# A change to a kernel

A Trainium2 kernel in raw Bass. Each change is traced through the code before it is run; then its result is given, and at the end why.

## The inputs

From the reference program:

~~~python
D_MODEL = 1024
BATCH = 1
SEQ = 256
DEPTH = 2
N_MIXERS = 4
EPS = 1e-6
Q_BLOCK = 128
CHUNK = 128
MLA_HEADS = 8
MLA_NOPE = 128
MLA_ROPE = 64
MLA_V = 128
MLA_Q_LORA = 384
MLA_KV_LORA = 256
ROPE_THETA = 10000.0
DIFF_HEADS = 8
DIFF_HD = D_MODEL // (2 * DIFF_HEADS)
MLSTM_HEADS = 8
MLSTM_QK = D_MODEL // 2 // MLSTM_HEADS
MLSTM_V = D_MODEL // MLSTM_HEADS
RET_HEADS = D_MODEL // 256
RET_QK = 256
RET_V = 2 * D_MODEL // RET_HEADS
FFN_HIDDEN = 2816
CONV_W = 3
DEPTH_2 = 1
HEAD_DIM = 64
MOBA_HEADS = 8
MOBA_BLOCK = 256
MOBA_TOPK = 3
DSA_HEADS = 8
DSA_MAX_TOPK = 256
IDX_HEADS = 8
IDX_DIM = 64
N_GROUPS = 4
EXPERTS_PER_GROUP = 8
N_EXPERTS = N_GROUPS * EXPERTS_PER_GROUP
EXPERT_TOPK = 2
EXPERT_FF = 512
DISPATCH_BLOCK = 256
Q_CHUNK = 128
RMS_EPS = 1e-6
NEG = -1e30
MOBA_WIDTH = MOBA_HEADS * HEAD_DIM
DSA_WIDTH = DSA_HEADS * HEAD_DIM
IDX_SCALE = (IDX_HEADS * IDX_DIM) ** -0.5
IN_COLS = sum(IN_SIZES)
SPLIT_POINTS = tuple(int(v) for v in np.cumsum(IN_SIZES)[:-1])
def setup_inputs(seed=0):
    out = dict(first_inputs(seed))
    for name, value in second_inputs(seed + 1).items():
        if name != "x":
            out[name + "_2"] = value
    return out
def setup_inputs(seed=0):
    import zlib
    import numpy as np
    out = dict(_drawn_inputs(seed))
    spreads = {}
    factors = {'ffn_conv_b': 3.262,
     'diff_subln_g': 3.859,
     'g_mix_2': 4.96,
     'g_ffn_2': 4.033,
     'b_group_2': 8.0,
     'b_expert_2': 8.0,
     'g_final_2': 2.836}
    for name, (base, spread) in spreads.items():
        noise = np.random.default_rng([zlib.crc32(name.encode()), seed]).standard_normal(out[name].shape)
        drawn = base * np.exp(spread * noise) if base else spread * noise
        out[name] = __import__('jax').numpy.asarray(drawn.astype(out[name].dtype))
    for name, factor in factors.items():
        out[name] = (out[name] * factor).astype(out[name].dtype)
    return out
~~~

## The kernel

This version passes the check below. Parts that the changes do not touch are left out, as marked.

~~~python
from contextlib import ExitStack
import numpy as np
import concourse.bass as bass
from concourse import mybir
F32 = mybir.dt.float32
F32R = mybir.dt.float32r
I32 = mybir.dt.int32
ALU = mybir.AluOpType
ACT = mybir.ActivationFunctionType
AX = mybir.AxisListType.X
P = 128
S = 256
NT = S // P
D = 1024
KT = D // P
EPS = 1e-6
# ... lines 17 to 20 left out
DH = 8
HD = 64
HD_SCALE = float(HD) ** -0.5
F = 2816
FT = F // P
FM = FT // 2
# ... lines 27 to 34 left out
PIECE = 2048
# ... lines 36 to 39 left out
C_ID, C_TRI, C_ONE, C_ZERO, C_IOTA = 0, 128, 256, 384, 512
# ... lines 41 to 44 left out
C_END = C_SIN + NT * HD
# ... lines 46 to 78 left out
    G, g = {}, 0
# ... lines 80 to 92 left out
        G[name] = g
        g += n
    W, w = {}, 0
# ... lines 96 to 101 left out
        W[name] = w
        w += n
    return G, W
def build(nc, A, cst, out):
    G, W = plan()
    ctx = ExitStack()
    with ctx:
        def sb(name, shape, dt=F32):
            return ctx.enter_context(nc.sbuf_tensor(name, shape, dt))
        def sem(name):
            return ctx.enter_context(nc.semaphore(name))
        bank = [ctx.enter_context(nc.psum_tensor(f"bank{b}", [P, 512], F32)) for b in range(8)]
# ... lines 114 to 118 left out
        cs = sb("cs", [P, C_END])
# ... lines 120 to 122 left out
        gpre, gpost = sb("gpre", [P, D]), sb("gpost", [P, D])
# ... lines 124 to 127 left out
        xn = sb("xn", [P, NT, D])
        xh, xl = sb("xh", [P, KT, S], F32R), sb("xl", [P, KT, S], F32R)
        hh, hl = sb("hh", [P, 4, S], F32R), sb("hl", [P, 4, S], F32R)
        st = sb("st", [P, 64])
        att = sb("att", [P, 4, 2, 2, 2])
        room = sb("room", [P, 11648])
        def view(at, n):
            return room[:, at:at + n]
        def r3(ap, **k):
            return ap.rearrange("p (a b) -> p a b", **k)
        qT, kT = r3(view(0, 2048), b=S), r3(view(2048, 2048), b=S)
        vtok = r3(view(4096, 2048), b=D)
        otok = r3(view(6144, 2048), b=D)
# ... lines 141 to 148 left out
        def prob(hd, j, maps, t, k0=0, n=S):
# ... lines 150 to 176 left out
        xT = r3(view(8192, 2048), b=S)
        flag = sb("flag", [P, 1], I32)
        wi, top8 = sb("wi", [P, NT, 8]), sb("top8", [P, NT, 8])
        ss_o, rs_o = sb("ss_o", [P, 16]), sb("rs_o", [P, 16])
# ... lines 181 to 187 left out
        bank_full = [sem(f"bank_full{b}") for b in range(8)]
        bank_moved = [sem(f"bank_moved{b}") for b in range(8)]
        arrived = [sem(f"arrived{b}") for b in range(RING)]
        chunks_used = sem("chunks_used")
        piece_here = [sem(f"piece_here{b}") for b in range(RING)]
        high_ready, low_ready, pieces_used = sem("high_ready"), sem("low_ready"), sem("pieces_used")
        x_high = sem("x_high")
        gpre_here, gpost_here = sem("gpre_here"), sem("gpost_here")
        s_const, s_rows, s_x, s_gains, s_mla = (
            sem(n) for n in ("s_const", "s_rows", "s_x", "s_gains", "s_mla"))
        vec = sem("vec")
        h_ready, h_squares = sem("h_ready"), sem("h_squares")
        xn_ready = sem("xn_ready")
        down_squares, down_ready = sem("down_squares"), sem("down_ready")
        roped = sem("roped")
        post_squares = sem("post_squares")
        neg_max, exped, probs = sem("neg_max"), sem("exped"), sem("probs")
        o_ready, scored, mixed_ready = sem("o_ready"), sem("scored"), sem("mixed_ready")
        lam_dots, lam_exps = sem("lam_dots"), sem("lam_exps")
        up_full, centre, conv_done = sem("up_full"), sem("centre"), sem("conv_done")
        conv_step, g_squared, g_inner, tanhed, g_half, hid_high, hid_ready = (
            sem(n) for n in ("conv_step", "g_squared", "g_inner", "tanhed", "g_half", "hid_high", "hid_ready"))
        params_set, ffn_full = sem("params_set"), sem("ffn_full")
        logits_max, logits_exp, mask_ready, flag_ready = (
            sem(n) for n in ("logits_max", "logits_exp", "mask_ready", "flag_ready"))
        sel_ready, selg_ready, xg_full, xg_ready, h1_full, h3_full, silu_ready, hidden_ready = (
            sem(n) for n in ("sel_ready", "selg_ready", "xg_full", "xg_ready", "h1_full", "h3_full",
                             "silu_ready", "hidden_ready"))
        hidT_full, hidT_ready, sgT_full, sgT_ready, y_full, y_ready, pos_step, moe_full = (
            sem(n) for n in ("hidT_full", "hidT_ready", "sgT_full", "sgT_ready", "y_full", "y_ready",
                             "pos_step", "moe_full"))
        out_ready, stored = sem("out_ready"), sem("stored")
        def full(eng, g):
            eng.wait_ge(bank_full[g % 8], g // 8 + 1)
        def moved(eng, g):
            eng.wait_ge(bank_moved[g % 8], g // 8 + 1)
# ... lines 224 to 227 left out
        def have(eng, c, turn):
            eng.wait_ge(arrived[c], 32 * turn + 32)
# ... lines 230 to 232 left out
        cos = r3(cs[:, C_COS:C_COS + NT * HD], b=HD)
        sin = r3(cs[:, C_SIN:C_SIN + NT * HD], b=HD)
        WIDTH = [PIECE] * W["end"]
# ... lines 236 to 241 stand in the diff
            def load(p, moves, turn=0):
                if p >= RING:
                    sp.wait_ge(low_ready, p - RING + 1 + RING * turn)
                for dst, src in moves:
                    sp.dma_start(dst, src).then_inc(piece_here[p % RING], 16)
# ... lines 247 to 253 left out
                    p += 1
            def rows_on(dst, src):
# ... lines 256 to 272 stand in the diff
            for l in range(2):
                for w in range(2):
                    rows_on(prow[44 * w:44 * w + 44, 2 * l, :], A["ffn_conv_w"][l, w])
# ... lines 276 to 281 left out
            sp.dma_start(lamp[:, :, :].rearrange("p a b -> p (a b)"),
                         A["diff_lambda"][0].rearrange("a b -> (a b)").partition_broadcast(P)).then_inc(s_gains, 16)
            sp.dma_start(br[:, 0:NG], A["b_group_2"][0].partition_broadcast(P)).then_inc(s_gains, 16)
            sp.dma_start(br[:, NG:], A["b_expert_2"][0].partition_broadcast(P)).then_inc(s_gains, 16)
            sp.dma_start(wr[:, :, 0:NG], A["w_group_2"][0].rearrange("(k p) n -> p k n", p=P)).then_inc(s_gains, 16)
            sp.dma_start(wr[:, :, NG:], A["w_expert_2"][0].rearrange("(k p) n -> p k n", p=P)).then_inc(s_gains, 16)
# ... lines 288 to 342 left out
            def pair(i, turn, first=False):
                for x, (name, k, n) in enumerate([("w1_2", KT, EF), ("w3_2", KT, EF), ("w2_2", 4, D)]):
                    for e in range(2):
# ... lines 346 to 348 left out
                        if not first:
                            sp.wait_ge(chunks_used, c + 1 + (turn - 1) * SLOTS)
                        elif c == 0:
                            sp.wait_ge(low_ready, W["end"])
                        elif c == 3:
                            sp.wait_ge(pieces_used, W["end"])
# ... lines 355 to 361 left out
            sp.wait_ge(flag_ready, 1)
# ... lines 363 to 367 left out
            sp.wait_ge(out_ready, NT)
            sp.dma_start(out[0].rearrange("(t p) d -> p t d", p=P), xn[:, :, :]).then_inc(stored, 16)
            sp.wait_ge(stored, 16)
        @block.gpsimd
        def _(pool):
            def lows(p, n=PIECE, turn=0):
                pool.wait_ge(high_ready, p + 1 + RING * turn)
# ... lines 375 to 389 left out
        def _(pe):
# ... lines 391 to 401 left out
            def product(out_, a, b, start, stop):
                first = pe.matmul(out_, a[0], b[0], start=start, stop=False)
                pe.matmul(out_, a[0], b[1], start=False, stop=False)
                return first, pe.matmul(out_, a[1], b[0], start=False, stop=stop)
            def transposes(g, blocks):
                b = begin(g)
                at = 0
                for n, src in enumerate(blocks):
                    rows, cols = src.shape[0], src.shape[1]
                    ins = pe.transpose(b[0:cols, at:at + rows], src, ident[0:rows, 0:rows])
                    if n == 0 and len(blocks) > 1:
                        behind(ins)
# ... lines 414 to 425 stand in the diff
                for ct in sorted(cols, key=lambda ct: group[ct]):
                    begin(group[ct])
                k0 = 0
                for n, ks in enumerate(k_counts):
                    p = p0 + n
                    pe.wait_ge(low_ready, p + 1)
                    w = parts(p, ks, sum(widths))
                    for ct in sorted(cols, key=lambda ct: group[ct]):
# ... lines 434 to 439 stand in the diff
                                                 k0 + k == 0, n == len(k_counts) - 1 and k == ks - 1)
                            behind(first)
# ... lines 442 to 444 left out
                    k0 += ks
            def by_feature(g, ws, x, kt):
# ... lines 447 to 452 stand in the diff
                end(ins, g)
            def square_out(name, p0, x):
                by_token(G[name], p0, x, [2] * (x[0].shape[1] // 2), [512, 512], order=lambda c, t: 2 * t + c)
            def attention(base, heads, maps, q_of, k_of, values, by_tokens, ready):
                sc, tr, ou, _ = attention_groups(base, heads, maps)
                for g in ready:
                    moved(pe, g)
                for s in range(heads + 3):
                    if s < heads:
                        for j in range(maps):
                            b = begin(sc[s, j])
                            for t in range(NT):
                                qs, ks = q_of(s, j), k_of(s, j)
                                for n in range(len(qs)):
                                    ins = pe.matmul(b[:, t * S:t * S + S], qs[n][:, t * P:t * P + P], ks[n],
                                                    start=n == 0, stop=n == len(qs) - 1)
                                    if t == 0:
                                        behind(ins)
                            end(ins, sc[s, j])
                    if 2 <= s < heads + 2:
                        hd = s - 2
                        pe.wait_ge(probs, att_done[0] + hd + 1)
                        b = begin(tr[hd])
                        for k in range(NT):
                            for t in range(NT):
                                ins = pe.transpose(b[:, k * S + t * P:k * S + t * P + P],
                                                   prob(hd, 0, maps, t, k * P, P), ident)
                        end(ins, tr[hd])
                    if s >= 3:
                        hd = s - 3
                        moved(pe, tr[hd])
                        b = begin(ou[hd])
                        if by_tokens:
                            for t in range(NT):
                                for k in range(NT):
                                    ins = pe.matmul(b[:, t * P:t * P + P], pT[:, hd % 2, k, t * P:t * P + P],
                                                    values(hd, k), start=k == 0, stop=k == NT - 1)
                        else:
                            v = [values(hd, k) for k in range(NT)]
                            m = v[0].shape[1]
                            at = 64 * (hd % 2) if m == 64 else 0
                            for k in range(NT):
                                ins = pe.matmul(b[at:at + m, 0:S], v[k], pT[:, hd % 2, k, :],
                                                start=k == 0, stop=k == NT - 1)
                        end(ins, ou[hd])
                att_done[0] += heads
# ... lines 499 to 502 left out
            X = (xh, xl)
            pe.wait_ge(s_const, 16)
# ... lines 505 to 554 left out
            pe.wait_ge(s_rows, 9 * 16)
# ... lines 556 to 560 left out
            def ffn(l):
                b = W[f"ffn{l}"]
                n0 = l * FT
                def up(p, j, turn=0):
                    pe.wait_ge(low_ready, p + 1 + RING * turn)
# ... lines 566 to 571 stand in the diff
                    ins.then_inc(up_full, 1)
                    owed[0] += 1
                def down(p, j, n, turn=0, start=False, stop=False):
                    pe.wait_ge(low_ready, p + 1 + RING * turn)
                    w = parts(p, 2, D)
                    for x in range(2):
                        pe.wait_ge(hid_ready, n + (n0 + 1 + x))
                        for t in range(NT):
                            for hf in range(2):
                                first, ins = product(bank[4 + 2 * t + hf][:, :],
                                                     [y[:, (j + x) % 4, t * P:t * P + P] for y in (hh, hl)],
# ... lines 583 to 590 stand in the diff
                for m in range(1, 3):
                    up(b + 3 * m - 1, 2 * m)
# ... lines 593 to 603 left out
            for n in range(8):
                pe.wait_ge(low_ready, W["qk"] + n + 1)
# ... lines 606 to 656 left out
            def halves(ap):
# ... lines 658 to 667 left out
            for t in range(NT):
                pe.wait_ge(mixed_ready, t + 1)
                for q in range(2):
                    transposes(G["mix_t"] + 2 * t + q, [siga[:, t, P * k:P * k + P] for k in range(4 * q, 4 * q + 4)])
            for g in range(4):
                moved(pe, G["mix_t"] + g)
# ... lines 674 to 682 stand in the diff
            b = begin(G["pos"])
            tri, one, zero = (cs[:, c:c + P] for c in (C_TRI, C_ONE, C_ZERO))
# ... lines 685 to 776 left out
        def _(act):
            ready = [0]
            def high_of(p, n=PIECE, turn=0):
                act.wait_ge(piece_here[p % RING], 32 * (p // RING + 1) + 32 * turn)
                if p >= PARTS:
                    act.wait_ge(pieces_used, p - PARTS + 1 + RING * turn)
                act.activation(high[:, p % PARTS, 0:n], raw[:, p % RING, 0:n], ACT.Copy).then_inc(high_ready, 1)
            def split(last):
                while ready[0] <= min(last, W["end"] - 1):
                    high_of(ready[0], WIDTH[ready[0]])
                    ready[0] += 1
            def squares(dst, src, junk, done):
                act.activation(junk, src, ACT.Square, accum_out=dst).then_inc(done, 1)
# ... lines 790 to 796 stand in the diff
            def copy(g, dst, src, func=ACT.Copy):
                full(act, g)
                act.activation(dst, src, func).then_inc(bank_moved[g % 8], 1)
# ... lines 800 to 822 stand in the diff
                for s in range(heads + 3):
                    c = s % 2
                    if s < heads:
                        act.wait_ge(neg_max, heads_done[0] + s + 1)
                        if maps == 2 and s >= 2:
                            full(act, tr[s - 2])
                        for j in range(maps):
                            for t in range(NT):
                                src = sc_sb[:, c, j, t, :] if biased else bank[sc[s, 0] % 8][:, t * S:t * S + S]
                                ins = act.activation(prob(s, j, maps, t), src, ACT.Exp,
                                                     bias=att[:, 1, c, j, t:t + 1], scale=scale,
                                                     accum_out=att[:, 2, c, j, t:t + 1])
                                if biased:
                                    ins.then_inc(exped, 1)
                                elif t == NT - 1:
                                    ins.then_inc(bank_moved[sc[s, 0] % 8], 1)
                    if 2 <= s < heads + 2:
                        g = tr[s - 2]
                        copy(g, pT[:, s % 2].rearrange("p k q -> p (k q)"), bank[g % 8][:, :])
# ... lines 842 to 850 stand in the diff
                squares(st[:, 6 + t:7 + t], bank[(G["mla_down"] + t) % 8][:, 0:QL], view(6144 + QL * t, QL), down_squares)
            split(W["uq"] + 1)
            for t in range(NT):
# ... lines 854 to 861 stand in the diff
                copy(g, view(512 * x, 512), bank[g % 8][:, :])
            for n in range(2):
                split(W["ukv"] + n + 2)
# ... lines 865 to 876 left out
            def tile(n, b, par):
                act.wait_ge(up_full, 1 + n)
                for a in range(2):
                    act.activation(fbuf[b][a], bank[b][:, a * S:a * S + S], ACT.Identity,
                                   bias=par(3, a), scale=par(1, a)).then_inc(centre, 1)
                act.wait_ge(conv_done, 1 + n)
                act.activation(fbuf[b][2], fbuf[b][0], ACT.Square, scale=0.044715 ** 0.5).then_inc(g_squared, 1)
                act.wait_ge(g_inner, 1 + n)
                act.activation(fbuf[b][5], fbuf[b][3], ACT.Tanh, scale=(2 / np.pi) ** 0.5).then_inc(tanhed, 1)
            def ffn(l):
                b = W[f"ffn{l}"]
                n0 = l * FT
# ... lines 889 to 918 stand in the diff
                split(W["v"] + 2 * hf + 3)
                for t in range(NT):
# ... lines 921 to 939 stand in the diff
            split(W["qa"] + 3)
            for t in range(NT):
# ... lines 942 to 959 left out
            for a, name, sig in [("a", "moba_att", siga), ("b", "dsa_att", sigb)]:
# ... lines 961 to 965 left out
                split(W["g" + a] + 6)
                def output(g, hd, b):
                    at = 64 * (hd % 2)
# ... lines 969 to 979 stand in the diff
            def pair(n):
                act.wait_ge(h1_full, 1 + n)
# ... lines 982 to 984 left out
                for hf in range(2):
                    act.wait_ge(y_full, 2 * n + (1 + hf))
                    act.activation(ysb[:, 512 * hf:512 * hf + 512], bank[1 + hf][:, :], ACT.Copy).then_inc(y_ready, 1)
# ... lines 988 to 996 left out
        def _(dve):
            steps = [0]
            def link(ins):
                steps[0] += 1
                ins.then_inc(vec, 1)
# ... lines 1002 to 1013 stand in the diff
            def blocks(ap, n):
                return ap[:, 0:n * P].rearrange("p (a b) -> p a b", b=P)
            x_parts = [0]
            def low_part(g, low_, high_, src, scale=None):
                x_parts[0] += 1
                dve.wait_ge(x_high, x_parts[0])
                if scale is None:
                    ins = dve.tensor_tensor(low_, src, high_, ALU.subtract)
# ... lines 1022 to 1062 stand in the diff
                    last = rotations["last"]
                    dve.wait_ge(last, rotations[last.name])
                rotations[done.name] = rotations.get(done.name, 0) + 1
                rotations["last"] = done
                src = bank[g % 8][:, off:off + nh * HD].rearrange("p (h two d) -> p h two d", two=2, d=32)
# ... lines 1068 to 1076 left out
                if dst is None:
                    dve.tensor_tensor(rr[:, t, 0:nh * HD], rt[:, 0, 0:nh * HD], rt[:, 1, 0:nh * HD],
                                      ALU.add).then_inc(roped, 1)
                else:
                    a, b = (rt[:, y, 0:HD].unsqueeze(1).to_broadcast([P, 2, HD]) for y in range(2))
                    dve.tensor_tensor(dst, a, b, ALU.add).then_inc(done, 1)
            exps_done = [0]
            def attention(base, heads, maps, scale, bias=None, output=None):
                sc, tr, ou, _ = attention_groups(base, heads, maps)
                for s in range(heads + 3):
                    if s < heads:
                        c = s % 2
                        for j in range(maps):
                            g = sc[s, j]
                            full(dve, g)
                            src = bank[g % 8][:, :].rearrange("p (t k) -> p t k", t=NT)
                            if bias:
                                ap, factor = bias(s)
                                dve.scalar_tensor_tensor(sc_sb[:, c, j], ap, factor, src, ALU.mult,
                                                         ALU.add).then_inc(bank_moved[g % 8], 1)
                                moved(dve, g)
                                src = sc_sb[:, c, j]
                            link(dve.tensor_reduce(att[:, 0, c, j, :], src, AX, ALU.max))
                        dve.tensor_scalar(att[:, 1, c, 0:maps, :], att[:, 0, c, 0:maps, :], -scale, None,
                                          ALU.mult).then_inc(neg_max, 1)
                    if 1 <= s <= heads:
                        hd, c = s - 1, (s - 1) % 2
                        if bias:
                            exps_done[0] += NT * maps
                            dve.wait_ge(exped, exps_done[0])
                        else:
                            moved(dve, sc[hd, 0])
                        link(dve.reciprocal(att[:, 3, c, 0:maps, :], att[:, 2, c, 0:maps, :]))
                        if maps == 2:
                            link(dve.tensor_scalar(att[:, 3, c, 1, :], att[:, 3, c, 1, :], st[:, 14:15], None, ALU.mult))
                            for t in range(NT):
                                p1 = prob(hd, 1, maps, t)
                                ins = dve.tensor_scalar(p1, p1, att[:, 3, c, 1, t:t + 1], None, ALU.mult)
                            link(ins)
                        for t in range(NT):
                            p0, r0 = prob(hd, 0, maps, t), att[:, 3, c, 0, t:t + 1]
                            if maps == 2:
                                ins = dve.scalar_tensor_tensor(p0, p0, r0, prob(hd, 1, maps, t), ALU.mult, ALU.add)
                            else:
                                ins = dve.tensor_scalar(p0, p0, r0, None, ALU.mult)
# ... lines 1122 to 1129 stand in the diff
            dve.wait_ge(s_mla, 32)
            for t in range(NT):
                dve.scalar_tensor_tensor(cqn[:, t, :], bank[(g + t) % 8][:, 0:QL], st[:, 20 + t:21 + t],
                                         gpost[:, 0:QL], ALU.mult, ALU.mult).then_inc(bank_moved[(g + t) % 8], 1)
            dve.wait_ge(down_squares, 4)
            rsqrt(st[:, 22:24], st[:, 8:10], 2, 1.0 / KVL)
            for t in range(NT):
# ... lines 1137 to 1143 stand in the diff
                dve.tensor_copy(krT[:, t * P:t * P + P], bank[g % 8][:, 2 * P:3 * P])
                x = [y[:, 3:5, t * P:t * P + P] for y in (xl, xh)]
                low_part(g, x[0], x[1], blocks(bank[g % 8], 2))
# ... lines 1147 to 1163 left out
            def tile(n, b, par):
# ... lines 1165 to 1176 left out
                dve.scalar_tensor_tensor(fbuf[b][3], fbuf[b][2], 1.0, x[0], ALU.add, ALU.mult).then_inc(g_inner, 1)
                dve.wait_ge(tanhed, n + 1)
                dve.scalar_tensor_tensor(fbuf[b][2], fbuf[b][5], 1.0, x[0], ALU.add, ALU.mult).then_inc(g_half, 1)
# ... lines 1180 to 1196 left out
            dve.wait_ge(s_gains, 5 * 16)
# ... lines 1198 to 1200 left out
            dve.tensor_reduce(st[:, 10:12], lp, AX, ALU.add).then_inc(lam_dots, 1)
            dve.wait_ge(lam_exps, 1)
            link(dve.tensor_tensor(st[:, 14:15], st[:, 12:13], st[:, 13:14], ALU.subtract))
            link(dve.tensor_scalar(st[:, 14:15], st[:, 14:15], LAM_INIT, -1.0, ALU.add, ALU.mult))
            link(dve.tensor_scalar(st[:, 15:16], subT[:, :], 1.0 - LAM_INIT, None, ALU.mult))
# ... lines 1206 to 1223 stand in the diff
            ffn(1)
            post(3, range(4, 8), None)
            x_transposed("x4", 4)
# ... lines 1227 to 1285 left out
            for g in [*range(G["pa"], G["pa"] + 4), *range(G["pb"], G["pb"] + 4)]:
                moved(dve, g)
# ... lines 1288 to 1294 stand in the diff
                    full(dve, g)
                    x = h[:, t, 512 * hf:512 * hf + 512]
                    dve.tensor_tensor(x, x, bank[g % 8][:, :], ALU.add).then_inc(bank_moved[g % 8], 1)
                moved(dve, G["hyb_o"] + 2 * t + 1)
# ... lines 1299 to 1305 stand in the diff
                g = G["router"] + t
                full(dve, g)
                dve.tensor_tensor(lg[:, t, :], bank[g % 8][:, 0:NG + NE], br[:, :], ALU.add).then_inc(bank_moved[g % 8], 1)
# ... lines 1309 to 1356 left out
            dve.tensor_reduce(st[:, 25:26], bank[g % 8][:, 2 * NE:3 * NE], AX, ALU.max).then_inc(bank_moved[g % 8], 1)
            moved(dve, g)
            dve.tensor_scalar(flag[:, :], st[:, 25:26], CAP + 0.5, None, ALU.is_gt).then_inc(flag_ready, 1)
# ... lines 1360 to 1366 left out
            def take(n):
                dve.wait_ge(xg_full, 1 + n)
                for q in range(2):
                    dve.tensor_copy(XgT[:, 4 * q:4 * q + 4, :], blocks(bank[2 + q], 4)).then_inc(xg_ready, 1)
# ... lines 1371 to 1414 left out
def kernel(**inputs):
# ... lines 1416 to 1424 left out
    cst = nc.dram_tensor("constants", (P, C_END), F32, kind="ExternalInput").ap()
# ... lines 1426 to 1429 left out
~~~

## The check

Each version is built for the chip and then run in the instruction-level simulator with its race detector on. The run must end, and the outputs must be finite and agree with the reference within bounds. A version can fail by a data race, a semaphore race, a deadlock, NaN or inf, wrong values, a read of memory that it has not written, or a refusal by the build. The simulator fills memory that was never written with NaN and refuses most reads of bytes that still belong to an earlier tile.

## Change 1, to the kernel above

~~~diff
--- before.py
+++ after.py
@@ -236,6 +236,9 @@
         for name, widths in [("dq", [5 * QL, 3 * QL]), ("dkv", [6 * (KVL + MR), 2 * (KVL + MR)]),
                              ("uq", [3 * 384] * 4), ("ki", [8 * 72])]:
             WIDTH[W[name]:W[name] + len(widths)] = widths
+        TILES = [(t, 0) for t in range(NT)]
+        TILE_HALVES = [(t, q) for t in range(NT) for q in range(2)]
+        HALVES = [(t, q) for q in range(2) for t in range(NT)]
         block = ctx.enter_context(nc.Block())
         @block.sync
         def _(sp):
@@ -256,17 +259,19 @@
                 sp.dma_start(dst, src.rearrange("(r m) -> r m", m=P)).then_inc(s_rows, 16)
             def pre_gains(n, src):
                 if n:
-                    sp.wait_ge(xn_ready, 2 * n)
+                    sp.wait_ge(xn_ready, 4 * n)
                 sp.dma_start(gpre[:, :], src.partition_broadcast(P)).then_inc(gpre_here, 16)
             def post_gains(n, src):
                 sp.wait_ge(*((h_ready, 2 * n) if n else (down_ready, 2)))
                 sp.dma_start(gpost[:, :], src.partition_broadcast(P)).then_inc(gpost_here, 16)
-            sp.dma_start(h[:, :, :], A["x"][0].rearrange("(t p) d -> p t d", p=P)).then_inc(s_x, 16)
-            sp.dma_start(cs[:, :], cst).then_inc(s_const, 16)
+            for t in range(NT):
+                sp.dma_start(h[:, t, :], A["x"][0, t * P:t * P + P, :]).then_inc(s_x, 16)
             pre_gains(0, A["norm_g"][0, 0])
+            sp.dma_start(cs[:, C_ID:C_ID + P], cst[:, C_ID:C_ID + P]).then_inc(s_const, 16)
             two = [(0, 4, 0, 512), (4, 4, 0, 512)]
             weights(W["dq"], A["mla_w_dq"][0], [(0, 5, 0, QL), (5, 3, 0, QL)])
             weights(W["dkv"], A["mla_w_dkv"][0], [(0, 6, 0, KVL + MR), (6, 2, 0, KVL + MR)])
+            sp.dma_start(cs[:, P:], cst[:, P:]).then_inc(s_const, 16)
             sp.dma_start(gpost[:, 0:QL], A["mla_q_norm_g"][0].partition_broadcast(P)).then_inc(s_mla, 16)
             sp.dma_start(gpost[:, QL:QL + KVL], A["mla_kv_norm_g"][0].partition_broadcast(P)).then_inc(s_mla, 16)
             weights(W["uq"], A["mla_w_uq"][0], [(0, 3, 384 * n, 384) for n in range(4)])
@@ -414,12 +419,18 @@
                     at += rows
                 end(ins, g)
             def x_transposed(name, site):
-                for t in range(NT):
-                    pe.wait_ge(xn_ready, 2 * site + t + 1)
-                    for q in range(2):
-                        transposes(G[name] + 2 * t + q, [xn[:, t, P * k:P * k + P] for k in range(4 * q, 4 * q + 4)])
-                for g in range(4):
-                    moved(pe, G[name] + g)
+                for q in range(2):
+                    for t in range(NT):
+                        pe.wait_ge(xn_ready, 4 * site + 2 * q + t + 1)
+                        transposes(G[name] + 2 * q + t, [xn[:, t, P * k:P * k + P] for k in range(4 * q, 4 * q + 4)])
+                for t in range(NT):
+                    moved(pe, G[name] + t)
+                late.extend([G[name] + 2, G[name] + 3])
+            late = []
+            def k_tile(k):
+                if k == 4:
+                    while late:
+                        moved(pe, late.pop(0))
             def by_token(g0, p0, x, k_counts, widths, order=None):
                 cols = [(c, t) for c in range(len(widths)) for t in range(NT)]
                 group = {ct: g0 + (order(*ct) if order else n) for n, ct in enumerate(cols)}
@@ -434,6 +445,7 @@
                         c, t = ct
                         at = sum(widths[:c])
                         for k in range(ks):
+                            k_tile(k0 + k)
                             first, ins = product(bank[group[ct] % 8][:, 0:widths[c]],
                                                  [y[:, k0 + k, t * P:t * P + P] for y in x],
                                                  [y[:, k, at:at + widths[c]] for y in w],
@@ -447,6 +459,7 @@
                 b = begin(g)
                 for n, w in enumerate(ws):
                     for k in range(kt):
+                        k_tile(k)
                         first, ins = product(b[:, n * S:n * S + S], [y[:, k] for y in w], [y[:, k, :] for y in x],
                                              k == 0, k == kt - 1)
                         behind(first)
@@ -566,6 +579,7 @@
                     w = [y[:, p % PARTS, :].rearrange("p (k a n) -> p k a n", a=2, n=P) for y in (high, low)]
                     for a in range(2):
                         for k in range(KT):
+                            k_tile(k)
                             first, ins = product(bank[j % 4][:, a * S:a * S + S], [y[:, k, a, :] for y in w],
                                                  [y[:, k, :] for y in X], k == 0, k == KT - 1)
                             behind(first)
@@ -583,8 +597,8 @@
                                                      [y[:, x, 512 * hf:512 * hf + 512] for y in w],
                                                      start and x == 0, stop and x == 1)
                                 behind(first)
-                    if stop:
-                        ins.then_inc(ffn_full, 1)
+                                if stop and x == 1:
+                                    ins.then_inc(ffn_full, 1)
                     owed[0] += 1
                 up(b, 0)
                 up(b + 1, 1)
@@ -674,9 +688,11 @@
             square_out("hyb_o", W["wout"], X)
             x_transposed("x5", 5)
             pe.wait_ge(s_gains, 16 * 5)
+            pe.wait_ge(s_const, 32)
             for t in range(NT):
                 b = begin(G["router"] + t)
                 for k in range(KT):
+                    k_tile(k)
                     ins = pe.matmul(b[:, 0:NG + NE], xT[:, k, t * P:t * P + P], wr[:, k, :], start=k == 0, stop=k == KT - 1)
                 end(ins, G["router"] + t)
             pe.wait_ge(mask_ready, 1)
@@ -790,7 +806,7 @@
             def h_sums(site):
                 for t in range(NT):
                     if site == 0:
-                        act.wait_ge(s_x, 16)
+                        act.wait_ge(s_x, 32)
                     else:
                         act.wait_ge(h_ready, 2 * (site - 1) + t + 1)
                     squares(st[:, t:t + 1], h[:, t, :], xn[:, t, :], h_squares)
@@ -800,23 +816,21 @@
             def high_part(g, dst, src, scale=1.0):
                 full(act, g)
                 act.activation(dst, src, ACT.Copy, scale=scale).then_inc(x_high, 1)
-            def high_tiles(name, first, n, halves=2, scale=1.0):
-                for t in range(NT):
-                    for q in range(halves):
-                        g = G[name] + halves * t + q
-                        high_part(g, xh[:, first + n * q:first + n * q + n, t * P:t * P + P],
-                                  bank[g % 8][:, 0:n * P].rearrange("p (a b) -> p a b", b=P), scale)
+            def high_tiles(name, order, n, first=0, scale=1.0):
+                for x, (t, q) in enumerate(order):
+                    g = G[name] + x
+                    high_part(g, xh[:, first + n * q:first + n * q + n, t * P:t * P + P],
+                              bank[g % 8][:, 0:n * P].rearrange("p (a b) -> p a b", b=P), scale)
             def tiles(g, dst, t, n):
                 copy(g, dst[:, 0:n, t * P:t * P + P], bank[g % 8][:, 0:n * P].rearrange("p (a b) -> p a b", b=P))
             def out_sums(banks):
                 for n, (b, wait) in enumerate(banks):
                     wait(act)
-                    squares(st[:, 2 + n:3 + n], bank[b][:, :], xn[:, n // 2, 512 * (n % 2):512 * (n % 2) + 512],
-                            post_squares)
+                    squares(st[:, 2 + n:3 + n], bank[b][:, :], view(6400 + 512 * n, 512), post_squares)
             def group_banks(g0):
                 return [((g0 + n) % 8, lambda e, g=g0 + n: full(e, g)) for n in range(4)]
             def ffn_banks(l):
-                return [(4 + n, lambda e: e.wait_ge(ffn_full, l + 1)) for n in range(4)]
+                return [(4 + n, lambda e, n=n: e.wait_ge(ffn_full, 4 * l + n + 1)) for n in range(4)]
             heads_done = [0]
             def attention(base, heads, maps, scale, biased, output):
                 sc, tr, ou, _ = attention_groups(base, heads, maps)
@@ -842,9 +856,9 @@
                     if s >= 3:
                         output(ou[s - 3], s - 3, bank[ou[s - 3] % 8])
                 heads_done[0] += heads
+            h_sums(0)
             split(1)
-            h_sums(0)
-            high_tiles("x0", 0, 4)
+            high_tiles("x0", HALVES, 4)
             split(W["dkv"] + 1)
             for t in range(NT):
                 full(act, G["mla_down"] + t)
@@ -854,8 +868,8 @@
                 full(act, G["mla_down"] + 2 + t)
                 squares(st[:, 8 + t:9 + t], bank[(G["mla_down"] + 2 + t) % 8][:, 0:KVL],
                         view(6144 + 2 * QL + KVL * t, KVL), down_squares)
-            high_tiles("mla_t", 0, 3, 1)
-            high_tiles("mla_t2", 3, 2, 1)
+            high_tiles("mla_t", TILES, 3)
+            high_tiles("mla_t2", TILES, 2, first=3)
             for x in range(4):
                 split(W["uq"] + x + 2)
                 g = G["mla_qn"] + x
@@ -889,30 +903,29 @@
                 for m in range(3):
                     for x in range(2):
                         j = 2 * m + x
-                        split(b + 3 * m + 1 + x)
+                        split(b + 3 * m + 2 + x)
                         tile(n0 + j, j % 4, lambda w, a: convT[:, l, w, a, j:j + 1])
-                    split(b + 3 * m + 3)
+                    split(b + 3 * m + 4)
                 with act.Fori(0, 4) as i:
                     for s in range(2):
                         for x in range(2):
-                            high_of(b + 10 + 3 * s + x, turn=i)
+                            high_of(b + 11 + 3 * s + x, turn=i)
                             if s == 0 and x == 0:
                                 act.wait_ge(params_set, i + (4 * l + 1))
                             j = 2 * s + x
                             tile(4 * i + (n0 + 6 + j), (6 + j) % 4, lambda w, a: cpar[:, w, a, j:j + 1])
-                        high_of(b + 12 + 3 * s, turn=i)
-                ready[0] = b + 3 * FM + 1
-                split(b + 3 * FM + 1)
+                        high_of(b + 13 + 3 * s, turn=i)
+                ready[0] = b + 3 * FM + 2
             h_sums(1)
-            high_tiles("x1", 0, 4)
+            high_tiles("x1", HALVES, 4)
             ffn(0)
             out_sums(ffn_banks(0))
             h_sums(2)
-            high_tiles("x2", 0, 4)
+            high_tiles("x2", HALVES, 4)
             act.wait_ge(lam_dots, 1)
             act.activation(st[:, 12:14], st[:, 10:12], ACT.Exp).then_inc(lam_exps, 1)
             for x in range(8):
-                split(W["qk"] + x + 2)
+                split(W["qk"] + x + 3)
                 g = G["diff_q"] + x
                 copy(g, view(512 * x, 512), bank[g % 8][:, :])
             for hf in range(2):
@@ -921,19 +934,23 @@
                     g = G["diff_v"] + 2 * hf + t
                     copy(g, vtok[:, t, 512 * hf:512 * hf + 512], bank[g % 8][:, :])
             split(W["v"] + 6)
-            attention(G["diff_att"], DH, 2, HD_SCALE, True,
-                      lambda g, hd, b: copy(g, otok[:, :, P * hd:P * hd + P],
-                                            b[:, 0:S].rearrange("p (t d) -> p t d", t=NT)))
+            def head_out(g, hd, b):
+                full(act, g)
+                for t in range(NT):
+                    act.activation(xl[:, hd, t * P:t * P + P], b[:, t * P:t * P + P], ACT.Square,
+                                   accum_out=ss_o[:, 8 * t + hd:8 * t + hd + 1])
+                copy(g, otok[:, :, P * hd:P * hd + P], b[:, 0:S].rearrange("p (t d) -> p t d", t=NT))
+            attention(G["diff_att"], DH, 2, HD_SCALE, True, head_out)
             act.wait_ge(o_ready, 1)
-            high_tiles("diff_t", 0, 4, scale=st[:, 15:16])
+            high_tiles("diff_t", TILE_HALVES, 4, scale=st[:, 15:16])
             split(W["diff_wo"] + 5)
             out_sums(group_banks(G["diff_o"]))
             h_sums(3)
-            high_tiles("x3", 0, 4)
+            high_tiles("x3", HALVES, 4)
             ffn(1)
             out_sums(ffn_banks(1))
             h_sums(4)
-            high_tiles("x4", 0, 4)
+            high_tiles("x4", HALVES, 4)
             split(W["ki"] + 2)
             for t in range(NT):
                 tiles(G["qi_t"] + t, qiT, t, 4)
@@ -969,11 +986,11 @@
                     high_part(g, hh[at:at + 64, hd // 2, :], b[at:at + 64, 0:S])
                 attention(G[name], 8, 1, HD_SCALE, True, output)
                 split(W["p" + a] + 3)
-            high_tiles("mix_t", 0, 4)
+            high_tiles("mix_t", TILE_HALVES, 4)
             split(W["end"])
             h_sums(5)
             for t in range(NT):
-                tiles(G["x5"] + 2 * t, xT, t, 4)
+                tiles(G["x5"] + t, xT, t, 4)
             for n in range(2):
                 act.wait_ge(logits_max, n + 1)
                 act.activation(r_exp[n], r_dif[n], ACT.Exp).then_inc(logits_exp, 1)
@@ -1002,12 +1019,21 @@
                 dve.wait_ge(vec, steps[0])
             def rsqrt(dst, src, n, scale):
                 v, a = st[:, 32:32 + n], st[:, 48:48 + n]
+                if n == 2:
+                    v2 = st[:, 34:36]
+                    dve.tensor_scalar(v2, src, -0.5 * scale, -0.5 * EPS, ALU.mult, ALU.add)
                 link(dve.tensor_scalar(v, src, scale, EPS, ALU.mult, ALU.add))
                 link(dve.tensor_scalar(a.bitcast(I32), v.bitcast(I32), 1, None, ALU.arith_shift_right))
                 link(dve.tensor_scalar(dst.bitcast(I32), a.bitcast(I32), -1, 0x5f3759df, ALU.mult, ALU.add))
                 for _ in range(3):
-                    link(dve.tensor_tensor(a, dst, dst, ALU.mult))
-                    link(dve.scalar_tensor_tensor(a, a, -0.5, v, ALU.mult, ALU.mult))
+                    if n == 2:
+                        for c in range(2):
+                            y = dst[:, c:c + 1]
+                            ins = dve.tensor_scalar(a[:, c:c + 1], y, y, v2[:, c:c + 1], ALU.mult, ALU.mult)
+                        link(ins)
+                    else:
+                        link(dve.tensor_tensor(a, dst, dst, ALU.mult))
+                        link(dve.scalar_tensor_tensor(a, a, -0.5, v, ALU.mult, ALU.mult))
                     link(dve.scalar_tensor_tensor(dst, a, 1.5, dst, ALU.add, ALU.mult))
             def spread(ap, *shape):
                 return ap.unsqueeze(len(ap.shape)).to_broadcast([P, *shape])
@@ -1022,41 +1048,40 @@
                 else:
                     ins = dve.scalar_tensor_tensor(low_, src, scale, high_, ALU.mult, ALU.subtract)
                 ins.then_inc(bank_moved[g % 8], 1)
-            def low_tiles(name, first, n, halves=2, scale=None):
-                for t in range(NT):
-                    for q in range(halves):
-                        g = G[name] + halves * t + q
-                        x = [y[:, first + n * q:first + n * q + n, t * P:t * P + P] for y in (xl, xh)]
-                        low_part(g, x[0], x[1], blocks(bank[g % 8], n), scale)
+            def low_tiles(name, order, n, first=0, scale=None):
+                for i, (t, q) in enumerate(order):
+                    g = G[name] + i
+                    x = [y[:, first + n * q:first + n * q + n, t * P:t * P + P] for y in (xl, xh)]
+                    low_part(g, x[0], x[1], blocks(bank[g % 8], n), scale)
             def normed(site):
                 dve.wait_ge(h_squares, 2 * site + 2)
                 rsqrt(st[:, 16:18], st[:, 0:2], 2, 1.0 / D)
                 dve.wait_ge(gpre_here, 16 * (site + 1))
-                for t in range(NT):
-                    dve.scalar_tensor_tensor(xn[:, t, :], h[:, t, :], st[:, 16 + t:17 + t], gpre[:, :],
+                for t, q in HALVES:
+                    x = slice(512 * q, 512 * q + 512)
+                    dve.scalar_tensor_tensor(xn[:, t, x], h[:, t, x], st[:, 16 + t:17 + t], gpre[:, x],
                                              ALU.mult, ALU.mult).then_inc(xn_ready, 1)
             def x_transposed(name, site):
                 normed(site)
-                low_tiles(name, 0, 4)
+                low_tiles(name, HALVES, 4)
             def post(site, banks, ring_groups):
-                dve.wait_ge(post_squares, 4 * site + 4)
-                link(dve.tensor_tensor(st[:, 18:20], st[:, 2:6].rearrange("p (t h) -> p t h", h=2)[:, :, 0],
-                                       st[:, 2:6].rearrange("p (t h) -> p t h", h=2)[:, :, 1], ALU.add))
-                rsqrt(st[:, 16:18], st[:, 18:20], 2, 1.0 / D)
                 dve.wait_ge(gpost_here, 16 * (site + 1))
                 for n, b in enumerate(banks):
                     t, hf = divmod(n, 2)
-                    ins = dve.scalar_tensor_tensor(xn[:, t, 512 * hf:512 * hf + 512], bank[b][:, :], st[:, 16 + t:17 + t],
-                                                   gpost[:, 512 * hf:512 * hf + 512], ALU.mult, ALU.mult)
+                    dve.wait_ge(post_squares, 4 * site + n + 1)
+                    ins = dve.tensor_tensor(xn[:, t, 512 * hf:512 * hf + 512], bank[b][:, :],
+                                            gpost[:, 512 * hf:512 * hf + 512], ALU.mult)
                     ins.then_inc(bank_moved[b] if ring_groups else vec, 1)
-                if ring_groups:
-                    for g in ring_groups:
-                        moved(dve, g)
-                else:
+                if not ring_groups:
                     steps[0] += 4
-                    dve.wait_ge(vec, steps[0])
-                for t in range(NT):
-                    dve.tensor_tensor(h[:, t, :], h[:, t, :], xn[:, t, :], ALU.add).then_inc(h_ready, 1)
+                sums = st[:, 2:6].rearrange("p (t h) -> p t h", h=2)
+                link(dve.tensor_tensor(st[:, 18:20], sums[:, :, 0], sums[:, :, 1], ALU.add))
+                rsqrt(st[:, 16:18], st[:, 18:20], 2, 1.0 / D)
+                for g in ring_groups or []:
+                    moved(dve, g)
+                for t in range(NT):
+                    dve.scalar_tensor_tensor(h[:, t, :], xn[:, t, :], st[:, 16 + t:17 + t], h[:, t, :],
+                                             ALU.mult, ALU.add).then_inc(h_ready, 1)
             rotations = {}
             def rope(g, t, nh, dst=None, done=roped, off=0):
                 if rotations:
@@ -1122,8 +1147,8 @@
                         ins.then_inc(probs, 1)
                     if s >= 3 and output:
                         output(ou[s - 3], s - 3, bank[ou[s - 3] % 8])
-            dve.wait_ge(s_const, 16)
             x_transposed("x0", 0)
+            dve.wait_ge(s_const, 32)
             g = G["mla_down"]
             dve.wait_ge(down_squares, 2)
             rsqrt(st[:, 20:22], st[:, 6:8], 2, 1.0 / QL)
@@ -1137,7 +1162,7 @@
                 dve.scalar_tensor_tensor(ckvn[:, t, :], bank[(g + 2 + t) % 8][:, 0:KVL], st[:, 22 + t:23 + t],
                                          gpost[:, QL:QL + KVL], ALU.mult, ALU.mult)
                 rope(g + 2 + t, t, 1, krr[:, t, :].rearrange("p (a b) -> p a b", a=2), down_ready, off=KVL)
-            low_tiles("mla_t", 0, 3, 1)
+            low_tiles("mla_t", TILES, 3)
             for t in range(NT):
                 g = G["mla_t2"] + t
                 dve.wait_ge(x_high, x_parts[0] + 1)
@@ -1206,18 +1231,11 @@
             attention(G["diff_att"], DH, 2, HD_SCALE, lambda s: (dist, -(2.0 ** -(s + 1.0)) / HD_SCALE))
             for hd in range(DH):
                 moved(dve, attention_groups(G["diff_att"], DH, 2)[2][hd])
-            sq = r3(view(0, NT * D), b=D)
-            for t in range(NT):
-                ins = dve.tensor_tensor(sq[:, t], otok[:, t], otok[:, t], ALU.mult)
-            link(ins)
-            for t in range(NT):
-                ins = dve.tensor_reduce(ss_o[:, 8 * t:8 * t + 8], sq[:, t].rearrange("p (h d) -> p h d", d=P), AX, ALU.add)
-            link(ins)
             rsqrt(rs_o[:, 0:16], ss_o[:, 0:16], 16, 1.0 / P)
             for t in range(NT):
                 o3 = otok[:, t].rearrange("p (h d) -> p h d", d=P)
                 dve.tensor_tensor(o3, o3, spread(rs_o[:, 8 * t:8 * t + 8], 8, P), ALU.mult).then_inc(o_ready, 1)
-            low_tiles("diff_t", 0, 4, scale=st[:, 15:16])
+            low_tiles("diff_t", TILE_HALVES, 4, scale=st[:, 15:16])
             full(dve, G["diff_o"] + 3)
             post(2, [(G["diff_o"] + n) % 8 for n in range(4)], range(G["diff_o"], G["diff_o"] + 4))
             x_transposed("x3", 3)
@@ -1288,7 +1306,7 @@
             for t in range(NT):
                 dve.tensor_tensor(siga[:, t, :], siga[:, t, :],
                                   mtmp[:, 2 * t:2 * t + 2, :].rearrange("p a b -> p (a b)"), ALU.add).then_inc(mixed_ready, 1)
-            low_tiles("mix_t", 0, 4)
+            low_tiles("mix_t", TILE_HALVES, 4)
             for t in range(NT):
                 for hf in range(2):
                     g = G["hyb_o"] + 2 * t + hf
@@ -1299,7 +1317,7 @@
                 dve.tensor_copy(st[:, 24:25], h[:, t, 0:1]).then_inc(h_ready, 1)
             normed(5)
             for t in range(NT):
-                g = G["x5"] + 2 * t + 1
+                g = G["x5"] + NT + t
                 full(dve, g)
                 dve.tensor_copy(xT[:, 4:8, t * P:t * P + P], blocks(bank[g % 8], 4)).then_inc(bank_moved[g % 8], 1)
             for t in range(NT):
~~~

### Trace

1. Hunks in order.
- Tables `TILES`, `TILE_HALVES`, `HALVES` are added.
- SP: `pre_gains` waits `xn_ready` 4n. `x` is loaded in two DMAs on `s_x`. `cs` is loaded as columns 0:128, then 128 onward, both on `s_const`, with the dq and dkv weight loads between.
- PE: `x_transposed` goes half-major, deferring the `moved` waits of groups +2 and +3 into `late`, drained by `k_tile(4)`. `ffn_full` rises once per bank. `s_const` 32 is waited before the router.
- ACT: `s_x` 32, tile order, junk of `out_sums` in `view(6400 + 512 * n, 512)`, per-bank `ffn_full` waits, `h_sums(0)` first, ffn and qk splits one piece further ahead, squares in `head_out` into `xl` and `ss_o`.
- DVE: a two-column `rsqrt`, tile order, `normed` in four pieces, `post` reordered, `s_const` 32 after x0, the squares of `otok` removed, x5 groups renumbered.

2. `xn_ready`. `normed` increments four times per site in the order (t0,q0), (t1,q0), (t0,q1), (t1,q1). PE waits `4 * site + 2 * q + t + 1`: at site 0 that is 1, 2, 3, 4; at site 5 it is 21 to 24. These match piece by piece. `pre_gains(n)` at 4n means all four reads of the old `gpre` are done.

3. Group numbering. PE puts (q,t) in `G[name] + 2 * q + t`; `HALVES` enumerates q outer, t inner, so index 2 is (t0,q1), the same group. For x5, ACT takes +0 and +1 into `xT` 0:4, and DVE takes `G["x5"] + NT + t`, that is +2 and +3, into `xT` 4:8. `diff_t` and `mix_t` keep t-major order through `TILE_HALVES`. The orders agree.

4. Can a consumer read k tiles 4 to 7 too early? For x0, dq has `ks` 5, so `k_tile(4)` comes in the first piece before its product. `up(b, 0)` drains x1 and x3 before the Fori, `by_feature` with `kt` 8 serves qk, and the router loop serves x5. The x4 consumer is left out. Could the ffn's bank 0 still hold a late group? `up(b, 0)` writes only bank 0 before k = 4; a clash needs group +2 or +3 on bank 0. The base group number is in left-out lines, so no fault is shown.

5. `ffn_full`. With `stop` and x = 1, the order is t, hf, banks 4, 5, 6, 7, giving 4l+1 to 4l+4. ACT waits `4 * l + n + 1` for bank 4+n, with `n=n` bound. PE may write bank 5 while ACT reads bank 4; those are different banks.

6. `post`. DVE waits `4 * site + n + 1`, after ACT's square of that bank, so the two readers of one bank are ordered. The junk of ACT's `out_sums` no longer touches `xn`. In the ffn case four `vec` increments are followed by `steps[0] += 4`; the next `link` waits past all of them. With ring groups, `moved` precedes reading `xn`. Row scale after gain equals the earlier product. The junk region 6400:8448 overlaps `otok`, but the diff transposes reading `otok` precede `diff_o`; the other room tenants are left out.

7. `rsqrt` with n = 2: `v2` = -0.5·scale·src - 0.5·EPS; each column computes y·y·v2, then (a+1.5)·y, the same Newton step. `v2` sits in `st` 34:36, inside the scratch range that n = 16 already uses. Its write precedes a linked op on the same engine, whose wait follows. Both pointer scalars are fp32, so they share a dtype as required.

8. `head_out`. Squares write `xl[:, hd, ...]`, hd 0 to 7, after q, k and v products have finished on PE, which runs in order before `ou`. The accumulators go to `ss_o[:, 8 * t + hd]`; all 16 are written before the last `copy` raises `bank_moved`, and DVE waits `moved` for every head. The later DVE writes of `xl` follow `x_high`. The removed links guarded only the removed work.

9. Ffn splits. Preamble reaches b+10 (m = 2). The loop then handles b+11 to b+16, and at turn 3 reaches b+34; `ready` = b+35. Before, b+34 was split after the loop, so the end demand on `pieces_used` is the same. In a middle trip m, `split(b + 3 * m + 2 + x)` needs count b+3m+3+x-PARTS. The preceding ups release up to about b+3m, so a PARTS of 3 or more gives no cycle; PARTS is left out. The qk lookahead is similar.

10. `s_x` has two DMAs and every shown wait asks for 32, the total. That is sound.

11. `s_const`: is the 16 as sound as that 32? The increments are `cs[:, C_ID:C_ID + P]` +16 and `cs[:, P:]` +16. PE keeps `pe.wait_ge(s_const, 16)` before using `ident`. Between the two issues stand dq (two pieces) and dkv (two pieces). `load` waits only `if p >= RING`; the Fori's six pieces per turn with `RING * turn` give RING 6, while these pieces appear to be 0 to 3. SP therefore issues the second constant DMA without waiting for the first. The Trainium skill's DMA page says each DMA's increments are up to 16 separate +1 writes from engines that finish independently, and that two DMAs in flight sharing one semaphore can satisfy the earlier threshold before the earlier one has landed.

12. Does anything else order them? The x load before is on `s_x`; the `gpre` load uses its own semaphore. No wait on `s_const` 16 appears in SP's shown lines before the second issue, and sharing the SP queue gives no completion order by the same page. So 16 can be met, for example, by 12 from the first and 4 from the second. PE would then transpose with part of `ident` unlanded. Of the other partial thresholds, `gpre_here` is gated by `xn_ready` and `piece_here` by `low_ready`. The new 32 waits on DVE and PE are totals and are fine.

13. Ranking: the only fault followed to an end is the `s_const` 16 wait, met at the first transpose. It is a wait that different increments can meet, and the unlanded `ident` read is its consequence. The forecast is a semaphore race; the remaining doubt is whether the detector treats two DMAs of one queue as ordered, and the left-out room and group numbers.

Verdict before the run: it fails with a semaphore race (chance of passing: 30 in 100).

### Result

The version failed with a semaphore race.

~~~text
SemaphoreRace: PE (I-955) waits for semaphore $135 s_const >= 16, which can be met by SP (I-55) (incremented it to 16) and also by SP (I-64) (incremented it to 32): on hardware the wait may pass after either.
~~~

## Trying a fix

Step 11 found it: PE's I-955 is `pe.wait_ge(s_const, 16)`; SP's I-55 loads the `C_ID` columns, I-64 `cs[:, P:]`. The eight weight DMAs between them order nothing. A separate semaphore for I-64 makes each wait count one DMA, without making SP wait.

~~~diff
--- before.py
+++ after.py
@@ -197,4 +197,5 @@
             sem(n) for n in ("s_const", "s_rows", "s_x", "s_gains", "s_mla"))
         vec = sem("vec")
+        s_tables = sem("s_tables")
         h_ready, h_squares = sem("h_ready"), sem("h_squares")
         xn_ready = sem("xn_ready")
@@ -272,5 +273,5 @@
             weights(W["dq"], A["mla_w_dq"][0], [(0, 5, 0, QL), (5, 3, 0, QL)])
             weights(W["dkv"], A["mla_w_dkv"][0], [(0, 6, 0, KVL + MR), (6, 2, 0, KVL + MR)])
-            sp.dma_start(cs[:, P:], cst[:, P:]).then_inc(s_const, 16)
+            sp.dma_start(cs[:, P:], cst[:, P:]).then_inc(s_tables, 16)
             sp.dma_start(gpost[:, 0:QL], A["mla_q_norm_g"][0].partition_broadcast(P)).then_inc(s_mla, 16)
             sp.dma_start(gpost[:, QL:QL + KVL], A["mla_kv_norm_g"][0].partition_broadcast(P)).then_inc(s_mla, 16)
@@ -689,5 +690,5 @@
             x_transposed("x5", 5)
             pe.wait_ge(s_gains, 16 * 5)
-            pe.wait_ge(s_const, 32)
+            pe.wait_ge(s_tables, 16)
             for t in range(NT):
                 b = begin(G["router"] + t)
@@ -1149,5 +1150,5 @@
                         output(ou[s - 3], s - 3, bank[ou[s - 3] % 8])
             x_transposed("x0", 0)
-            dve.wait_ge(s_const, 32)
+            dve.wait_ge(s_tables, 16)
             g = G["mla_down"]
             dve.wait_ge(down_squares, 2)
~~~

Only the identity load now raises `s_const`, so 16 means that `ident` has landed; `s_tables` at 16 covers the remaining columns on PE and DVE. One semaphore is added: numbered from $135 in the printed order, the list stays below 256. The other multi-DMA waits shown count totals. Doubt remains over left-out readers of the tables, bank numbers, `PARTS` and the tenants of `room`, any of which the first error could have hidden. Chance of passing: 77 in 100.

The patched version passed the check.

The pass confirms that the split load is sound under the check with one semaphore per DMA; it was not run on a chip. The patch cures the fault and gives up only one semaphore. The forecast's "count totals" is false of `piece_here`, `gpre_here`, `gpost_here` and `arrived`, whose waits take running counts: `low_ready` in `load`, `xn_ready` in `pre_gains` and `h_ready` in `post_gains` hold the first three apart, and the loads on `arrived` are left out. The other hunks passed together, none tested alone.

## Why change 1 failed

For a wait for at least a count of DMA increments, an increment that it does not count is safe only when ordered after the wait or after the increments that it counts. The second `cs` load was ordered after neither.

The message names the wait and the two loads that can meet it, and the Trainium skill's DMA page gives the mechanism. By that page a run on a chip could go wrong too: PE may transpose with part of `ident` missing (not run).

Before the change, one DMA filled all of `cs`, so 16 was the whole count.

The trace in hindsight. Steps 11 and 12 decided it.

Step 6 is false in "the other room tenants are left out": `xT = r3(view(8192, 2048), b=S)` is printed and shares 8192 to 8448 with the new junk. The shown lines fill it only at x5, after the last shown `post`.

The result settles step 13's doubt about the detector: the checker does not order the two SP loads by their queue. The patched version keeps the other edits, so its pass shows no failure from them there. Step 4 (qk's `kt`, the bank base) and step 9 (`PARTS`) rested on left-out lines.

To carry over. When one DMA is split into several on the same semaphore, recheck every existing wait on it: a threshold below the new total can be met by a later DMA, unless that DMA's increment is ordered after the wait or after the increments that the wait counts.
